# A change to a kernel

A Trainium2 kernel in Tile for eight cores. Each change is traced through the code before it is run; then its result is given, and at the end why.

## The inputs

From the reference program:

~~~python
D_MODEL = 2048
BATCH = 1
SEQ = 256
DEPTH = 1
CHUNK = 64
D_MIX = D_MODEL
D_ATTN = D_MIX // 2
D_POOL = D_MIX - D_ATTN
HEAD_DIM = 128
N_HEADS = D_ATTN // HEAD_DIM
POOL_WINDOWS = (2, 4, 8, 16)
N_POOL_GROUPS = len(POOL_WINDOWS)
POOL_GROUP_DIM = D_POOL // N_POOL_GROUPS
D_FF = ((8 * D_MODEL // 3 + 127) // 128) * 128
Q_BLOCK = 128
N_MOD = 9
D_IN_PROJ = 3 * D_ATTN + N_HEADS + D_POOL
EPS = 1e-6
kernel_name = "hybrid_fox_pool_macaron_block"
_drawn_inputs = setup_float32
def setup_float32(seed: int = 0) -> dict:
    key = jax.random.key(0)
    ks = jax.random.split(key, 20)
    L = DEPTH
    return {
        "x": _nrm(ks[0], (BATCH, SEQ, D_MODEL), 1.0),
        "c": _nrm(ks[1], (BATCH, D_MODEL), 1.0),
        "w_ada": _nrm(ks[2], (L, D_MODEL, N_MOD * D_MODEL), 0.5 * D_MODEL ** -0.5),
        "b_ada": _nrm(ks[3], (L, N_MOD * D_MODEL), 0.02),
        "ffn1_norm_g": 1.0 + _nrm(ks[4], (L, D_MODEL), 0.05),
        "ffn1_w_in": _nrm(ks[5], (L, D_MODEL, 2 * D_FF), D_MODEL ** -0.5),
        "ffn1_w_out": _nrm(ks[6], (L, D_FF, D_MODEL), D_FF ** -0.5),
        "mix_norm_g": 1.0 + _nrm(ks[7], (L, D_MODEL), 0.05),
        "w_in": _nrm(ks[8], (L, D_MODEL, D_IN_PROJ), D_MODEL ** -0.5),
        "b_forget": jax.random.uniform(ks[9], (L, N_HEADS), jnp.float32, 1.0, 4.0),
        "q_norm_g": 1.0 + _nrm(ks[10], (L, HEAD_DIM), 0.05),
        "k_norm_g": 1.0 + _nrm(ks[11], (L, HEAD_DIM), 0.05),
        "pool_w": _nrm(ks[12], (L, N_POOL_GROUPS, POOL_GROUP_DIM, POOL_GROUP_DIM), POOL_GROUP_DIM ** -0.5),
        "pool_scale": 1.0 + _nrm(ks[13], (L, D_POOL), 0.1),
        "w_out": _nrm(ks[14], (L, D_MIX, D_MODEL), D_MIX ** -0.5),
        "ffn2_norm_g": 1.0 + _nrm(ks[15], (L, D_MODEL), 0.05),
        "ffn2_w_in": _nrm(ks[16], (L, D_MODEL, 2 * D_FF), D_MODEL ** -0.5),
        "ffn2_w_out": _nrm(ks[17], (L, D_FF, D_MODEL), D_FF ** -0.5),
        "final_norm_g": 1.0 + _nrm(ks[18], (D_MODEL,), 0.05),
    }
def setup_float32(seed=0):
    import zlib
    import numpy as np
    out = dict(_drawn_inputs(seed))
    spreads = {}
    factors = {'b_ada': 2.884,
     'ffn1_norm_g': 7.48,
     'mix_norm_g': 5.109,
     'q_norm_g': 8.0,
     'k_norm_g': 8.0,
     'pool_scale': 2.864,
     'ffn2_norm_g': 7.303}
    for name, (base, spread) in spreads.items():
        noise = np.random.default_rng([zlib.crc32(name.encode()), seed]).standard_normal(out[name].shape)
        drawn = base * np.exp(spread * noise) if base else spread * noise
        out[name] = __import__('jax').numpy.asarray(drawn.astype(out[name].dtype))
    for name, factor in factors.items():
        out[name] = (out[name] * factor).astype(out[name].dtype)
    return out
def setup_inputs():
    return {k: jnp.asarray(v).astype(jnp.bfloat16) for k, v in setup_float32(0).items()}
~~~

## The kernel

This version passes the check below. Parts that the changes do not touch are left out, as marked.

~~~python
import concourse.bass as bass
from concourse import mybir
BF = mybir.dt.bfloat16
F32 = mybir.dt.float32
I32 = mybir.dt.int32
AF = mybir.ActivationFunctionType
ALU = mybir.AluOpType
AX = mybir.AxisListType
GROUPS = [list(range(8))]
FF = 688
EPS = 1e-6
# ... lines 12 to 18 stand in the diff
        "c": (None, a),
        "w_ada": (None, a, None),
        "ffn1_w_out": (None, a, None),
        "ffn2_w_out": (None, a, None),
        "b_forget": (None, a),
    }
def kernel(tc, ins, outs):
    nc = tc.nc
    out = outs[0]
    V, A, T, P = nc.vector, nc.scalar, nc.tensor, nc.gpsimd
    pid = nc.sync.partition_id()
    grp = pid // 2
    vgrp = nc.vector.partition_id() // 2
    def mm(o, l, r, start, stop):
        return T.matmul(o, l, r, start=start, stop=stop)
    with tc.sbuf_pool(name="const", bufs=1) as cp, tc.sbuf_pool(
        name="wts", bufs=1
    ) as wp, tc.sbuf_pool(name="act", bufs=1) as ap_, tc.psum_pool(
        name="ps", bufs=1
    ) as pp:
        def bank(i, shape=(128, 512), dt=F32, name="bk"):
            return pp.tile(list(shape), dt, name=f"{name}{i}", tag=f"b{i}", bufs=1)
        gath = [
            cp.tile([36, len(g), 512], BF, name=f"gath{i}")
            for i, g in enumerate(AG_GROUPS)
        ]
        rs = [cp.tile([128, 2048], BF, name=f"rs{h}") for h in range(2)]
        hz = [cp.tile([128, 128, 16], BF, name=f"hz{h}") for h in range(2)]
        ofull = [hz[h][:].rearrange("p t k -> p (t k)").rearrange("p (r f) -> p r f", r=8) for h in range(2)]
        shared = [t[:] for t in gath + rs + hz]
        coll = tc.collective(replica_groups=GROUPS, shared_outs=shared, sems=26)
        cc = coll.__enter__()
        nsem = [0]
        def send(dst, src, acquire=None, **pat):
            sem = cc.sems[nsem[0]]
            nsem[0] += 1
            inc = cc.remote_dma_broadcast_einops(dst, src, remote_sem=sem, **pat)
            cc.wait_inc(sem, inc, acquire=[acquire if acquire is not None else dst])
# ... lines 57 to 59 left out
        def wdma(o, i, rate=330.0):
# ... lines 61 to 65 left out
            while j >= 0 and ahead < 2.4:
                ahead += wdmas[j][1]
                j -= 1
            if j >= 0:
                tc.add_manual_dep(
                    d.ins,
                    wdmas[j][0].ins.name,
# ... lines 73 to 79 left out
        xin, zns = [], []
        def load_x(h):
            t = wp.tile([128, 2048], BF, name=f"x{h}", tag="wo", bufs=6)
            zns.append(wp.tile([128, 2048], BF, name=f"zn{h}", tag="wo", bufs=6))
            nc.sync.dma_start(out=t[:], in_=ins["x"][0, h * 128 : h * 128 + 128, :])
            xin.append(t)
        ada_src = ins["w_ada"][0].rearrange("(k p) n -> p k n", p=128)
        ada_w = {}
        def load_ada(c):
            t = wp.tile([128, 2, 2048], BF, name="ada", bufs=3)
            for q in range(4):
                wdma(
                    t[:, :, q * 512 : q * 512 + 512],
                    ada_src[:, :, c * 2048 + q * 512 : c * 2048 + q * 512 + 512],
                )
            ada_w[c] = t
        def load_win(name):
            src = ins[name][0].rearrange("(k p) (two n) -> p k two n", p=128, two=2)
            ts = []
            for k in range(16):
                t = wp.tile([128, 2, FF], BF, name="win", bufs=16)
                for a in range(2):
                    wdma(t[:, a, :], src[:, k, a, bass.ds(pid * FF, FF)])
                ts.append(t)
            return ts
        def load_wo(name):
            src = ins[name][0]
            ts = []
            for o, n in KT:
                t = wp.tile([128, 2048], BF, name="wo", bufs=6)
                for q in range(2):
                    wdma(t[0:n, q * 1024 : q * 1024 + 1024], src[o : o + n, q * 1024 : q * 1024 + 1024])
                ts.append(t)
            return ts
        cv = cp.tile([2, 128], BF, name="cv")
        A.dma_start(out=cv[:], in_=ins["c"][0, :].rearrange("(k p) -> k p", p=128))
# ... lines 116 to 145 stand in the diff
        nc.sync.dma_start(out=bfg[:], in_=ins["b_forget"][0:1, 0:1].to_broadcast([128, 1]))
        gfin = cp.tile([128, 256], BF, name="gfin")
        for b in range(8):
            nc.sync.dma_start(
                out=gfin[b * 16 : b * 16 + 16, :],
                in_=ins["final_norm_g"][b * 256 : b * 256 + 256]
                .unsqueeze(0)
                .to_broadcast([16, 256]),
            )
        vi = cp.tile([128, 128], F32, name="vi")
        P.iota(vi[:], [[1, 128]], base=0, channel_multiplier=-1, allow_small_or_imprecise_dtypes=True)
        ri = cp.tile([36, 1], I32, name="ri")
        P.iota(ri[:], [[0, 1]], base=0, channel_multiplier=1)
        fi = cp.tile([128, 128], F32, name="fi")
        P.iota(fi[:], [[1, 128]], base=1, channel_multiplier=0, allow_small_or_imprecise_dtypes=True)
        vm = cp.tile([128, 128], I32, name="vm")
        P.iota(vm[:], [[1, 128]], base=128, channel_multiplier=-1)
        bi = cp.tile([128, 128], F32, name="bi")
        P.iota(bi[:], [[1, 8], [0, 16]], base=0, channel_multiplier=0, allow_small_or_imprecise_dtypes=True)
        ident = cp.tile([128, 128], BF, name="ident")
        V.tensor_scalar(ident[:], vi[:], 0.0, None, op0=ALU.is_equal)
        rif = cp.tile([36, 1], F32, name="rif")
        V.tensor_scalar(ri[:], ri[:], 3, None, op0=ALU.bitwise_and)
        V.tensor_copy(rif[:], ri[:])
        sel4 = cp.tile([36, 4], BF, name="sel4")
        V.tensor_scalar(sel4[:], fi[0:36, 0:4], -1.0, rif[:, 0:1], op0=ALU.add, op1=ALU.is_equal)
        epsb = cp.tile([128, 1], F32, name="epsb")
        V.memset(epsb[:], EPS)
        def rsqrt(dst, src, n, scale, E=V):
            w = ap_.tile([128, 2, n], F32, name=f"rsq{n}", bufs=4)
            m, t, y = w[:, 0, :], w[:, 1, :], dst
            E.tensor_scalar(m, src, -0.5 * scale, -0.5 * EPS, op0=ALU.mult, op1=ALU.add)
# ... lines 178 to 184 stand in the diff
                    E.scalar_tensor_tensor(y, t, 1.5, y, op0=ALU.add, op1=ALU.mult)
                else:
# ... lines 187 to 231 stand in the diff
                    T.matmul(
                        pa[32 * a : 32 * a + 32, :],
                        cb[:, k, :],
                        ada_w[c][:, k, a * 512 : a * 512 + 512],
                        start=k == 0,
# ... lines 237 to 244 stand in the diff
                    parts[i][0:128:32, 0 : j + 1, :].rearrange("p c f -> p (c f)"),
                    acquire=gath[i][0:32, :, :],
# ... lines 247 to 262 stand in the diff
                if c % 3 == 0:
                    V.tensor_copy(modc[:, c, :], pm[:, j, :])
                elif c % 3 == 1:
                    s = c // 3
                    V.scalar_tensor_tensor(
                        modc[:, c, :], pm[:, j, :], 1.0, gcol[:, s * 16 : s * 16 + 16],
                        op0=ALU.add, op1=ALU.mult,
# ... lines 270 to 278 stand in the diff
                    V.tensor_scalar(
                        h1[h][:, k, :], src, modc[:, 1, k : k + 1], modc[:, 0, k : k + 1],
                        op0=ALU.mult, op1=ALU.add,
                    )
                else:
                    A.activation(
# ... lines 285 to 291 stand in the diff
        def own_x(b):
            px = bank(b, (128, 16, 32), BF, "px")
            for k in range(16):
                T.transpose(px[:, k, :], xo[:, k * 128 : k * 128 + 128], ident[0:32, 0:32])
            V.tensor_copy(x32[:], px[:].rearrange("p k (h t) -> p h t k", h=2))
        def ffn_in(pw, lhs, w, k):
            for (o, n), p in zip(CB, pw):
                mm(p[:, 0 : 2 * n], lhs(k), w[k][:, :, o : o + n], k == 0, k == 15)
        def ffn_act(pw):
            a = ap_.tile([128, FF], BF, name="actv", bufs=2)
            for (o, n), p in zip(CB, pw):
                s = ap_.tile([128, 256], F32, name="silu", bufs=2)
# ... lines 304 to 324 stand in the diff
        def y_tile():
            return ap_.tile([128, 2048], BF, name="y", bufs=2)
        def rs_send(h, y, i):
            c = slice(i * 1024, i * 1024 + 1024)
            send(rs[h][:, c], y[:, c], rearrange="R (S t) f -> S (R t) f", sizes={"t": 16})
        sel16 = cp.tile([128, 16], BF, name="sel16")
# ... lines 331 to 337 stand in the diff
            for k in range(16):
                mm(ps[:, :, k], rs[h][:, k * 128 : k * 128 + 128], sel16[:], True, True)
            V_.tensor_mul(t[:], ps, modc[:, 3 * s + 2, :].unsqueeze(1).to_broadcast([128, 16, 16]))
            V_.tensor_add(x32[:, h], x32[:, h], t[:])
            V_.tensor_mul(q[:], x32[:, h], x32[:, h])
            V_.tensor_reduce(r[:], q[:], axis=AX.X, op=ALU.add)
            return r
        def chain2(h, s, bk, r):
            mm(bk[:, 256:272], ones[:], r[:], True, True)
            rr = ap_.tile([128, 16], F32, name="rr", bufs=2)
            rsqrt(rr[:], bk[:, 256:272], 16, 1.0 / 2048)
            return rr
        def chain3(h, s, rr):
            xs = ap_.tile([128, 16, 16], F32, name="xs", bufs=2)
            hl = ap_.tile([128, 16, 16], BF, name="hl", bufs=2)
            bc = lambda c: modc[:, c, :].unsqueeze(1).to_broadcast([128, 16, 16])
            V.tensor_mul(xs[:], x32[:, h], bc(3 * s + 1))
            V.tensor_mul(xs[:], xs[:], rr[:].unsqueeze(2).to_broadcast([128, 16, 16]))
            V.tensor_add(hl[:], xs[:], bc(3 * s))
            send(
                hz[h][:].rearrange("p t k -> p (t k)").rearrange("p (r f) -> p r f", r=8),
                hl[:].rearrange("p t k -> p (t k)"),
                acquire=hz[h][:],
                repeat="R p f -> S p R f",
            )
        lh1 = [lambda k, h=h: h1[h][:, k, :] for h in range(2)]
        lhh = [lambda k, h=h: hz[h][:, :, k] for h in range(2)]
        wA = [bank(i, name="w") for i in (0, 1, 2)]
        wB = None
# ... lines 367 to 373 stand in the diff
                if wB is None:
                    wB = [bank(i, name="w") for i in (3, 4, 5)]
                ffn_in(wB, lh1[1], win1, kb)
                kb += 1
        aA = ffn_act(wA)
        V.tensor_scalar(vm[:], vm[:], 15, None, op0=ALU.bitwise_and)
        V.tensor_scalar(sel16[:], vm[:, 0:16], 0.0, None, op0=ALU.is_equal)
# ... lines 381 to 391 stand in the diff
            for j in range(4):
# ... lines 393 to 414 stand in the diff
        wdma(wu[:, :, 256:257], msrc[:, :, bass.ds(pid + 3072, 1)])
        qsrc = ins["w_in"][0][:, 0:3072].rearrange("(k p) (three n) -> p k three n", p=128, three=3)
        for k in range(0, 16, 4):
            for i in range(3):
                wdma(wqkv[:, k : k + 4, i, :], qsrc[:, k : k + 4, i, bass.ds(pid * 128, 128)], 180.0)
            wdma(wu[:, k : k + 4, 0:256], msrc[:, k : k + 4, bass.ds(grp * 256 + 3080, 256)])
        wpool = wp.tile([128, 2, 128], BF, name="wpool")
        wdma(
            wpool[:],
            ins["pool_w"][0].rearrange("g (i c) d -> c (g i) d", i=2)[
                :, bass.ds(grp * 2, 2), bass.ds((pid % 2) * 128, 128)
            ],
        )
        wmo = wp.tile([128, 2, 2048], BF, name="wmo", bufs=1)
        for i in range(2):
            for q in range(2):
                wdma(
                    wmo[:, i, q * 1024 : q * 1024 + 1024],
                    ins["w_out"][0, bass.ds(pid * 128 + i * 1024, 128), q * 1024 : q * 1024 + 1024],
                )
        def out_j(y, h, aT, w, j, b):
            o = bank(b, name="o")
            for k in range(6):
                n = KT[k][1]
                mm(o[:], aT[0:n, k, :], w[k][0:n, j * 512 : j * 512 + 512], k == 0, k == 5)
# ... lines 440 to 458 stand in the diff
        cmask = cp.tile([128, 128], BF, name="cmask")
        V.tensor_scalar(cmask[:], vi[:], 0.0, NEG, op0=ALU.is_gt, op1=ALU.mult)
        nb = cp.tile([128, 1], F32, name="nb")
        V.tensor_copy(nb[:], bfg[:])
# ... lines 463 to 472 stand in the diff
        wc = cp.tile([128, 3], F32, name="wc")
        V.tensor_copy(wc[:, 0:1], wt[:, bass.ds(vgrp, 1)])
        V.reciprocal(wc[:, 1:2], wc[:, 0:1])
        V.tensor_scalar(wc[:, 2:3], wc[:, 0:1], -128.0, None, op0=ALU.add)
        band = cp.tile([128, 3, 128], BF, name="band")
        bt = cp.tile([128, 2, 128], F32, name="bt")
        V.tensor_scalar(bt[:, 0, :], vi[:], wc[:, 0:1], None, op0=ALU.is_lt)
        V.scalar_tensor_tensor(bt[:, 0, :], vi[:], 0.0, bt[:, 0, :], op0=ALU.is_ge, op1=ALU.mult)
        V.scalar_tensor_tensor(band[:, 1, :], bt[:, 0, :], wc[:, 1:2], ident[:], op0=ALU.mult, op1=ALU.subtract)
        V.tensor_scalar(bt[:, 1, :], fi[:], wc[:, 0:1], None, op0=ALU.min)
        V.reciprocal(bt[:, 1, :], bt[:, 1, :])
        V.tensor_mul(bt[:, 0, :], bt[:, 0, :], bt[:, 1, :])
        V.tensor_sub(band[:, 0, :], bt[:, 0, :], ident[:])
        V.tensor_scalar(band[:, 2, :], vi[:], wc[:, 2:3], wc[:, 1:2], op0=ALU.is_lt, op1=ALU.mult)
        kT = cp.tile([128, 2, 128], BF, name="kT")
# ... lines 488 to 499 stand in the diff
            z = ap_.tile([128, 4], F32, name="zf", bufs=2)
            for i in range(2):
# ... lines 502 to 508 stand in the diff
            V.tensor_scalar(qk[:, 0, :], pq[:, 0:128], ss[:, 2:3], None, op0=ALU.mult)
            V.tensor_scalar(qk[:, 1, :], pq[:, 128:256], ss[:, 3:4], None, op0=ALU.mult)
            V.scalar_tensor_tensor(z[:, 3:4], z[:, 0:1], 0.0, z[:, 2:3], op0=ALU.max, op1=ALU.add)
            V.tensor_copy(nlf[:, h, 0, :], z[:, 3:4].to_broadcast([128, 128]))
            V.tensor_sub(nlf[:, h, 1, :], z[:, 3:4].to_broadcast([128, 128]), nlf[:, h, 0, :])
            A.activation(uu[:, h, :], pu[:, 0:256], AF.Copy)
            V.tensor_copy(vv[:, h, :], pq[:, 256:384])
            return qk
        def attn2(h, qk, b):
            pt = bank(b, (128, 2, 128), BF, "pqt")
            for i in range(2):
                T.transpose(pt[:, i, :], qk[:, i, :], ident[:])
            qT = ap_.tile([128, 128], BF, name="qT", bufs=2)
            V.tensor_scalar(qT[:], pt[:, 0, :], gq[:, 0:1], None, op0=ALU.mult)
            A.activation(kT[:, h, :], pt[:, 1, :], AF.Copy, scale=gcol[:, 49:50])
            return qT
        def attn3(h, qT, b):
            n = h + 1
            N = 128 * n
            S = bank(b, (128, 256), F32, "S")
            tr2 = tri[:].rearrange("p a b -> p (a b)")
            for lo in range(2):
                mm(S[:, 0:N], nlf[:, 0, lo, :], tr2[:, 0:N], lo == 0, False)
                if h:
                    mm(S[:, 128:256], nlf[:, 1, lo, :], tri[:, 0, :], False, False)
            mm(S[:, N - 128 : N], ident[:], cmask[:], False, False)
# ... lines 535 to 541 stand in the diff
            V.tensor_scalar(pn[:, 0:n, :].rearrange("p a b -> p (a b)"), pr[:, 0:N], st[:, 2:3], None, op0=ALU.mult)
            return pn
        def pool1(h, mixT, b1, b2):
            pp1 = bank(b1, (128, 2, 128), F32, "pp1")
            for i in range(2):
                mm(pp1[:, i, :], uu[:, h, i * 128 : i * 128 + 128], band[:, h, :], True, h == 0)
                if h:
                    mm(pp1[:, i, :], uu[:, 0, i * 128 : i * 128 + 128], band[:, 2, :], False, True)
            pT = ap_.tile([128, 2, 128], BF, name="pT", bufs=2)
            A.activation(pT[:], pp1[:], AF.Copy)
            pp2 = bank(b2, (128, 128), F32, "pp2")
# ... lines 553 to 565 stand in the diff
            V.tensor_copy(mixT[:, 0, :], po[:])
        def mix_out(h, mixT, banks):
            y = y_tile()
            for j in range(4):
# ... lines 570 to 610 stand in the diff
        rg = cp.tile([36, 2], F32, name="rg")
        for hf in range(2):
            V.tensor_scalar(rg[:, hf : hf + 1], rif[:], 2.0, float(hf), op0=ALU.mult, op1=ALU.add)
            V.tensor_scalar(selg[:, hf, :], bi[0:36, :], rg[:, hf : hf + 1], None, op0=ALU.is_equal)
        gate = cp.tile([128, 256], F32, name="gate")
        xf = cp.tile([128, 2, 256], F32, name="xf")
        def to_rows(h, b):
            xc = ap_.tile([128, 2, 8, 16], F32, name="xc", bufs=1)
            V.tensor_copy(xc[:], x32[:, h].rearrange("p t (b j) -> p j b t", j=2))
            pr = bank(b, (128, 256), F32, "rows")
            for j in range(2):
                mm(pr[:, j * 128 : j * 128 + 128], xc[:, j].rearrange("p b t -> p (b t)"), identf[:], True, True)
            V.tensor_copy(xf[:, h, :], pr[:])
        wA = [bank(i, name="w") for i in (0, 1, 2)]
        wB = None
# ... lines 626 to 639 stand in the diff
                    wB = [bank(i, name="w") for i in (3, 4, 5)]
# ... lines 641 to 657 stand in the diff
        def fin_send(h, y):
            send(
                rs[h][:].rearrange("p (r f) -> p r f", r=8), y[:],
                acquire=rs[h][:],
                rearrange="R (S t) (b f) -> S (b t) R f", sizes={"t": 16, "b": 8},
            )
# ... lines 664 to 682 stand in the diff
            V.tensor_add(xf[:, h, :], xf[:, h, :], t[:])
            V.scalar_tensor_tensor(
                junk[:], xf[:, h, :], 1.0, xf[:, h, :], op0=ALU.mult, op1=ALU.mult, accum_out=ss[:, 0:1]
            )
            return bk, ss
        def fin2(h, bk, ss):
            mm(bk[:, 256:257], s2[:], ss[:, 0:1], True, True)
            rsqrt(ss[:, 1:2], bk[:, 256:257], 1, 1.0 / 2048)
            o = ap_.tile([128, 256], BF, name="on", bufs=2)
            V.scalar_tensor_tensor(o[:], xf[:, h, :], ss[:, 1:2], gfin[:], op0=ALU.mult, op1=ALU.mult)
            send(ofull[h], o[:], acquire=hz[h][:], repeat="R (b t) f -> S (R t) b f", sizes={"t": 16})
        def fin3(h):
            for q in range(2):
                c = slice(q * 1024, q * 1024 + 1024)
                (nc.scalar if h and q else nc.sync).dma_start(
                    out=out[0, h * 128 : h * 128 + 128, c],
                    in_=ofull[h][:, q * 4 : q * 4 + 4, :].rearrange("p b f -> p (b f)"),
                )
        out_j(yB, 1, aTB, wo2, 0, 3)
        fA = fin1(0, 6)
        out_j(yB, 1, aTB, wo2, 1, 4)
        out_j(yB, 1, aTB, wo2, 2, 3)
        fin2(0, *fA)
        out_j(yB, 1, aTB, wo2, 3, 4)
        fin_send(1, yB)
        fin3(0)
        fB = fin1(1, 0)
        fin2(1, *fB)
        fin3(1)
        man.__exit__(None, None, None)
        coll.__exit__(None, None, None)
~~~

## The check

Each version is built for the chip and then run in the instruction-level simulator with its race detector on. The run must end, and the outputs must be finite and agree with the reference within bounds. A version can fail by a data race, a semaphore race, a deadlock, NaN or inf, wrong values, a read of memory that it has not written, or a refusal by the build. The simulator fills memory that was never written with NaN and refuses most reads of bytes that still belong to an earlier tile. Tile gives a tile its slot at its first write; tiles of one tag take their slots in the order in which the code first writes them, while other ready work may be reordered; a deadlock over slots is found when the kernel is built. The race detector takes semaphore waits and drains, with what follows from them, as order. Queue order serves between TensorE's matmuls and transposes, except in the row-tile case below; on another engine it does not order a compute instruction's write after an earlier compute instruction's read, whatever the distance. It also counts as data races, when nothing orders them, two engines on one PSUM bank and 32-partition quadrant, reads included; two matmuls from different row tiles of one tiling mode into one bank and quadrant; and two Pool instructions in which different Q7 cores both read or both write the same 16 partitions, the cores being counted from each operand's start partition. A wait on an engine's compute instruction covers its earlier compute instructions. Most reads of SBUF or PSUM bytes last written under another tensor's name are refused, padding included.

## Change 1, to the kernel above

~~~diff
--- before.py
+++ after.py
@@ -12,7 +12,7 @@
 NEG = -1.0e30
 KT = [(0, 128), (128, 128), (256, 128), (384, 128), (512, 128), (640, 48)]
 CB = [(0, 256), (256, 256), (512, 176)]
-AG_GROUPS = [[0, 1], [2], [3, 4], [5], [6, 7], [8]]
+AG_GROUPS = [[0, 1], [2, 3, 4], [5], [6, 7], [8]]
 def input_shard_spec():
     a = ("core_a", "core_b", "hbm")
     return {
@@ -116,30 +116,27 @@
         load_x(0)
         load_ada(0)
         load_ada(1)
-        vecs = cp.tile([52, 128], BF, name="vecs")
+        load_x(1)
+        vecs = cp.tile([51, 128], BF, name="vecs")
         for i, n in enumerate(["ffn1_norm_g", "mix_norm_g", "ffn2_norm_g"]):
-            A.dma_start(
+            nc.sync.dma_start(
                 out=vecs[i * 16 : i * 16 + 16, :],
                 in_=ins[n][0, :].rearrange("(k p) -> k p", p=128),
             )
-        A.dma_start(out=vecs[48:49, :], in_=ins["q_norm_g"][0:1, :])
-        A.dma_start(out=vecs[49:50, :], in_=ins["k_norm_g"][0:1, :])
+        bsrc = ins["b_ada"][0, :].rearrange("(c a f) -> a c f", c=9, a=4)
+        nc.sync.dma_start(out=gath[0][32:36, :, :], in_=bsrc[:, 0:2, :])
+        nc.sync.dma_start(out=vecs[48:49, :], in_=ins["q_norm_g"][0:1, :])
+        nc.sync.dma_start(out=vecs[49:50, :], in_=ins["k_norm_g"][0:1, :])
         nc.sync.dma_start(
             out=vecs[50:51, :], in_=ins["pool_scale"][0:1, bass.ds(pid * 128, 128)]
         )
-        nc.sync.dma_start(
-            out=vecs[51:52, :], in_=ins["pool_scale"][0:1, bass.ds(pid * 128, 128)]
-        )
-        bsrc = ins["b_ada"][0, :].rearrange("(c a f) -> a c f", c=9, a=4)
-        A.dma_start(out=gath[0][32:36, :, :], in_=bsrc[:, 0:2, :])
-        load_x(1)
+        win1 = load_win("ffn1_w_in")
         xo = cp.tile([32, 2048], BF, name="xo")
         for h in range(2):
             nc.sync.dma_start(
                 out=xo[h * 16 : h * 16 + 16, :],
                 in_=ins["x"][0, bass.ds(pid * 16 + h * 128, 16), :],
             )
-        win1 = load_win("ffn1_w_in")
         for i, g in list(enumerate(AG_GROUPS))[1:]:
             nc.sync.dma_start(out=gath[i][32:36, :, :], in_=bsrc[:, g[0] : g[-1] + 1, :])
         bfg = cp.tile([128, 1], BF, name="bfg")
@@ -178,7 +175,7 @@
             E.tensor_scalar(
                 y.bitcast(I32), m.bitcast(I32), -0.5, 519526879.0, op0=ALU.mult, op1=ALU.add
             )
-            for _ in range(3):
+            for _ in range(2):
                 E.tensor_mul(t, y, y)
                 E.tensor_mul(t, t, m)
                 if E is V:
@@ -187,45 +184,47 @@
                     E.tensor_scalar(t, t, 1.5, None, op0=ALU.add)
                     E.tensor_mul(y, y, t)
         zT = [None, None]
+        ssx = cp.tile([128, 2, 4], F32, name="ssx")
         def prep_x(h):
-            ss = ap_.tile([128, 4], F32, name="ssx", bufs=2)
+            ss = ssx[:, h, :]
             zn, x = zns[h], xin[h]
+            A.activation(zn[:, 0:1024], x[:, 0:1024], AF.Square, accum_out=ss[:, 0:1])
+            V.scalar_tensor_tensor(
+                zn[:, 1024:2048], x[:, 1024:2048], 1.0, x[:, 1024:2048],
+                op0=ALU.mult, op1=ALU.mult, accum_out=ss[:, 1:2],
+            )
+            V.tensor_add(ss[:, 2:3], ss[:, 0:1], ss[:, 1:2])
+            rsqrt(ss[:, 3:4], ss[:, 2:3], 1, 1.0 / 2048)
             if h == 0:
-                A.activation(zn[:, 0:1024], x[:, 0:1024], AF.Square, accum_out=ss[:, 0:1])
-                V.scalar_tensor_tensor(
-                    zn[:, 1024:2048], x[:, 1024:2048], 1.0, x[:, 1024:2048],
-                    op0=ALU.mult, op1=ALU.mult, accum_out=ss[:, 1:2],
-                )
-                V.tensor_add(ss[:, 2:3], ss[:, 0:1], ss[:, 1:2])
-                rsqrt(ss[:, 3:4], ss[:, 2:3], 1, 1.0 / 2048)
                 for g in range(2):
                     c = slice(g * 1024, g * 1024 + 1024)
                     V.tensor_scalar(zn[:, c], x[:, c], ss[:, 3:4], None, op0=ALU.mult)
-            else:
-                A.activation(zn[:], x[:], AF.Square, accum_out=ss[:, 2:3])
-                rsqrt(ss[:, 3:4], ss[:, 2:3], 1, 1.0 / 2048, P)
-                for g in range(2):
-                    c = slice(g * 1024, g * 1024 + 1024)
-                    P.tensor_scalar(zn[:, c], x[:, c], ss[:, 3:4], None, op0=ALU.mult)
+        wz = cp.tile([128, 512], BF, name="wz")
+        V.memset(wz[:], 0.5)
+        def warm(n, b):
+            pw = bank(b, name="warm")
+            for _ in range(n):
+                mm(pw[:], ident[:], wz[:], True, True)
         def prep_T(h, banks):
             ts = [bank(b, (128, 8, 128), BF, "zT") for b in banks]
             for k in range(16):
                 T.transpose(ts[k % 2][:, k // 2, :], zns[h][:, k * 128 : k * 128 + 128], ident[:])
             zT[h] = ts
-        prep_x(0)
         pc = bank(5, (128, 2), BF, "pc")
         T.transpose(pc[:], cv[:], ident[0:2, 0:2])
         cact = cp.tile([128, 2], F32, name="cact")
         A.activation(cact[:], pc[:], AF.Silu)
         cb = cp.tile([128, 2, 32], BF, name="cb")
         A.activation(cb[:], cact[:].unsqueeze(2).to_broadcast([128, 2, 32]), AF.Copy)
+        warm(8, 2)
+        prep_x(0)
         prep_T(0, (6, 7))
         parts = {}
         chunk_of = {c: (i, j) for i, g in enumerate(AG_GROUPS) for j, c in enumerate(g)}
         def ada_mm(c, b):
             i, j = chunk_of[c]
             if j == 0:
-                parts[i] = cp.tile([128, 2, 512], BF, name="part", bufs=2)
+                parts[i] = cp.tile([128, 3, 512], BF, name="part", bufs=2)
             pa = bank(b, name="pa")
             for k in range(2):
                 for a in range(4):
@@ -237,8 +236,10 @@
                         stop=k == 1,
                         tile_position=(0, 32 * a),
                     )
-            A.activation(parts[i][:, j, 0:256], pa[:, 0:256], AF.Copy)
-            V.tensor_copy(parts[i][:, j, 256:512], pa[:, 256:512])
+            if c % 2:
+                A.activation(parts[i][:, j, :], pa[:], AF.Copy)
+            else:
+                V.tensor_copy(parts[i][:, j, :], pa[:])
             if j == len(AG_GROUPS[i]) - 1:
                 send(
                     gath[i][0:32, :, :].rearrange("p c f -> p (c f)"),
@@ -247,16 +248,17 @@
                     repeat="R a f -> S (R a) f",
                 )
         ada_mm(0, 0)
+        warm(3, 2)
         ada_mm(1, 1)
-        pv = bank(5, (128, 52), BF, "pv")
-        T.transpose(pv[:], vecs[:], ident[0:52, 0:52])
-        gcol = cp.tile([128, 52], F32, name="gcol")
+        pv = bank(5, (128, 51), BF, "pv")
+        T.transpose(pv[:], vecs[:], ident[0:51, 0:51])
+        gcol = cp.tile([128, 51], F32, name="gcol")
         V.tensor_copy(gcol[:], pv[:])
         prep_x(1)
         modc = cp.tile([128, 9, 16], F32, name="modc")
         def mods(i, b):
             g = AG_GROUPS[i]
-            pm = bank(b, (128, 2, 16), F32, "pm")
+            pm = bank(b, (128, 3, 16), F32, "pm")
             for j, c in enumerate(g):
                 for q in range(4):
                     mm(pm[:, j, q:16:4], gath[i][:, j, q * 128 : q * 128 + 128], sel4[:], True, True)
@@ -270,9 +272,10 @@
                     )
                 else:
                     V.tensor_scalar(modc[:, c, :], pm[:, j, :], 1.0 if c == 5 else 0.5, None, op0=ALU.mult)
+        warm(12, 0)
         mods(0, 2)
         h1 = [hz[h][:].rearrange("p t k -> p (t k)").rearrange("p (k t) -> p k t", k=16) for h in range(2)]
-        def modulate(h):
+        def modulate(h, between=lambda k: None):
             for k in range(16):
                 src = zT[h][k % 2][:, k // 2, :]
                 if k % 2 == 0:
@@ -285,7 +288,12 @@
                         h1[h][:, k, :], src, AF.Identity,
                         scale=modc[:, 1, k : k + 1], bias=modc[:, 0, k : k + 1],
                     )
-        modulate(0)
+                between(k)
+        def z_second(k):
+            if k % 2 and k < 8:
+                c = slice(k // 2 * 512, k // 2 * 512 + 512)
+                A.activation(zns[1][:, c], xin[1][:, c], AF.Copy, scale=ssx[:, 1, 3:4])
+        modulate(0, z_second)
         wo1 = load_wo("ffn1_w_out")
         load_ada(2)
         x32 = cp.tile([128, 2, 16, 16], F32, name="x32")
@@ -304,21 +312,24 @@
                 A.activation(s[:, 0:n], p[:, 0:n], AF.Silu)
                 V.tensor_mul(a[:, o : o + n], s[:, 0:n], p[:, n : 2 * n])
             return a
-        def ffn_T(a, b):
-            pt = bank(b, (128, 6, 128), BF, "pt")
+        def ffn_T1(a, b):
+            pt = bank(b, (128, 3, 128), BF, "pt")
             aT = ap_.tile([128, 6, 128], BF, name="actT", bufs=2)
-            for i, (o, n) in enumerate(KT):
-                T.transpose(pt[0:n, i, :], a[:, o : o + n], ident[:])
-                if i == 1:
-                    A.activation(aT[:, 0:2, :], pt[:, 0:2, :], AF.Copy)
-                if i == 3:
-                    V.tensor_copy(aT[:, 2:4, :], pt[:, 2:4, :])
-            A.activation(aT[:, 4, :], pt[:, 4, :], AF.Copy)
-            V.tensor_copy(aT[0:48, 5, :], pt[0:48, 5, :])
+            for i in range(3):
+                T.transpose(pt[:, i, :], a[:, i * 128 : i * 128 + 128], ident[:])
+            A.activation(aT[:, 0:3, :], pt[:], AF.Copy)
             return aT
-        def evac(y, j, p):
+        def ffn_T2(a, aT, b):
+            pt = bank(b, (128, 3, 128), BF, "pt")
+            for i in range(3, 6):
+                o, n = KT[i]
+                T.transpose(pt[0:n, i - 3, :], a[:, o : o + n], ident[:])
+            V.tensor_copy(aT[:, 3:5, :], pt[:, 0:2, :])
+            V.tensor_copy(aT[0:48, 5, :], pt[0:48, 2, :])
+        def evac(y, how, p, j=None):
+            j = how if j is None else j
             o = y[:, j * 512 : j * 512 + 512]
-            if j % 2:
+            if how % 2:
                 V.tensor_copy(o, p)
             else:
                 A.activation(o, p, AF.Copy)
@@ -331,7 +342,7 @@
         ones = cp.tile([128, 128], F32, name="ones")
         def chain1(h, s, bk):
             V_ = V
-            t = ap_.tile([128, 16, 16], F32, name="t3", bufs=2)
+            t = ap_.tile([128, 16, 16], F32, name="t3", bufs=1)
             q = ap_.tile([128, 16, 16], F32, name="sq", bufs=2)
             r = ap_.tile([128, 16], F32, name="red", bufs=2)
             ps = bk[:, 0:256].rearrange("p (t k) -> p t k", k=16)
@@ -367,7 +378,7 @@
         kb = 0
         for k in range(16):
             ffn_in(wA, lh1[0], win1, k)
-            if k == 2:
+            if k == 5:
                 prep_T(1, (3, 4))
                 modulate(1)
             if k >= 6 and k % 3 != 2:
@@ -381,11 +392,17 @@
         V.memset(ones[:], 1.0)
         s2 = cp.tile([128, 128], F32, name="s2")
         V.tensor_scalar(s2[:], vm[:], 0.0, None, op0=ALU.is_equal)
-        for _ in range(2):
-            ffn_in(wB, lh1[1], win1, kb)
-            kb += 1
-        aTA = ffn_T(aA, 7)
-        own_x(7)
+        def fill1(n):
+            nonlocal kb
+            for _ in range(n):
+                if kb < 16:
+                    ffn_in(wB, lh1[1], win1, kb)
+                    kb += 1
+        fill1(3)
+        aTA = ffn_T1(aA, 7)
+        fill1(1)
+        ffn_T2(aA, aTA, 6)
+        fill1(1)
         oA = [bank(i, name="o") for i in (0, 1, 2, 6)]
         def out_k(o, aT, w, k):
             n = KT[k][1]
@@ -393,22 +410,23 @@
                 mm(o[j][:], aT[0:n, k, :], w[k][0:n, j * 512 : j * 512 + 512], k == 0, k == 5)
         for k in range(6):
             out_k(oA, aTA, wo1, k)
-            if k < 3 and kb < 16:
-                ffn_in(wB, lh1[1], win1, kb)
-                kb += 1
+            if k < 2:
+                fill1(1)
         yA = y_tile()
         for j in range(4):
             evac(yA, j, oA[j][:])
             if j % 2:
                 rs_send(0, yA, j // 2)
-        while kb < 16:
-            ffn_in(wB, lh1[1], win1, kb)
-            kb += 1
+        fill1(16)
         load_ada(3)
         load_ada(4)
+        own_x(5)
         ada_mm(2, 7)
         aB = ffn_act(wB)
-        aTB = ffn_T(aB, 7)
+        ada_mm(3, 6)
+        aTB = ffn_T1(aB, 7)
+        ada_mm(4, 0)
+        ffn_T2(aB, aTB, 6)
         wqkv = wp.tile([128, 16, 3, 128], BF, name="wqkv")
         wu = wp.tile([128, 16, 257], BF, name="wu")
         msrc = ins["w_in"][0].rearrange("(k p) n -> p k n", p=128)
@@ -440,19 +458,16 @@
             evac(y, j, o[:])
         yB = y_tile()
         out_j(yB, 1, aTB, wo1, 0, 3)
+        out_j(yB, 1, aTB, wo1, 1, 4)
         mods(1, 5)
-        ada_mm(3, 7)
         cA = bank(6, name="chain")
         rA = chain1(0, 0, cA)
-        out_j(yB, 1, aTB, wo1, 1, 4)
+        out_j(yB, 1, aTB, wo1, 2, 3)
+        rrA = chain2(0, 0, cA, rA)
         rs_send(1, yB, 0)
-        rrA = chain2(0, 0, cA, rA)
-        out_j(yB, 1, aTB, wo1, 2, 3)
-        ada_mm(4, 7)
+        chain3(0, 1, rrA)
         out_j(yB, 1, aTB, wo1, 3, 4)
         rs_send(1, yB, 1)
-        mods(2, 5)
-        chain3(0, 1, rrA)
         tri = cp.tile([128, 2, 128], BF, name="tri")
         V.tensor_scalar(tri[:, 0, :], vi[:], 0.0, None, op0=ALU.is_ge)
         V.memset(tri[:, 1, :], 1.0)
@@ -463,10 +478,6 @@
         gq = cp.tile([128, 1], F32, name="gq")
         V.tensor_scalar(gq[:], gcol[:, 48:49], 128.0**-0.5, None, op0=ALU.mult)
         load_ada(5)
-        cB = bank(6, name="chain")
-        rB = chain1(1, 0, cB)
-        rrB = chain2(1, 0, cB, rB)
-        chain3(1, 1, rrB)
         wt = cp.tile([128, 4], F32, name="wt")
         for g in range(4):
             V.memset(wt[:, g : g + 1], float(2 << g))
@@ -488,12 +499,12 @@
         vv = cp.tile([128, 2, 128], BF, name="vv")
         uu = cp.tile([128, 2, 256], BF, name="uu")
         nlf = cp.tile([128, 2, 2, 128], BF, name="nlf")
-        def qkvu(h, b0, b1):
-            pq, pu = bank(b0, name="pq"), bank(b1, (128, 257), F32, "pu")
-            for k in range(16):
+        def qkvu_banks(b0, b1):
+            return bank(b0, name="pq"), bank(b1, (128, 257), F32, "pu")
+        def qkvu(h, pq, pu, k0, k1):
+            for k in range(k0, k1):
                 mm(pq[:, 0:384], lhh[h](k), wqkv[:, k, :, :].rearrange("p a f -> p (a f)"), k == 0, k == 15)
                 mm(pu[:], lhh[h](k), wu[:, k, :], k == 0, k == 15)
-            return pq, pu
         def attn1(h, pq, pu):
             ss = ap_.tile([128, 4], F32, name="ssq", bufs=2)
             junk = ap_.tile([128, 2, 128], F32, name="junk", bufs=2)
@@ -502,7 +513,7 @@
                 A.activation(junk[:, i, :], pq[:, i * 128 : i * 128 + 128], AF.Square, accum_out=ss[:, i : i + 1])
             V.tensor_scalar(z[:, 0:1], pu[:, 256:257], nb[:, 0:1], -1.0, op0=ALU.add, op1=ALU.mult)
             V.scalar_tensor_tensor(z[:, 1:2], z[:, 0:1], -1.0, z[:, 0:1], op0=ALU.mult, op1=ALU.max)
-            rsqrt(ss[:, 2:4], ss[:, 0:2], 2, 1.0 / 128, P if h else V)
+            rsqrt(ss[:, 2:4], ss[:, 0:2], 2, 1.0 / 128)
             A.activation(z[:, 2:3], z[:, 1:2], AF.Exp, scale=-1.0)
             A.activation(z[:, 2:3], z[:, 2:3], AF.Ln, bias=1.0)
             qk = ap_.tile([128, 2, 128], BF, name="qk", bufs=2)
@@ -535,7 +546,7 @@
             mm(S[:, 0:N], qT[:], kT[:, 0:n, :].rearrange("p a b -> p (a b)"), False, True)
             st = ap_.tile([128, 4], F32, name="st", bufs=2)
             V.tensor_reduce(st[:, 0:1], S[:, 0:N], axis=AX.X, op=ALU.max, negate=True)
-            pr = ap_.tile([128, 256], F32, name="pr", bufs=2)
+            pr = ap_.tile([128, 256], F32, name="pr", bufs=1)
             A.activation(pr[:, 0:N], S[:, 0:N], AF.Exp, bias=st[:, 0:1], accum_out=st[:, 1:2])
             V.reciprocal(st[:, 2:3], st[:, 1:2])
             pn = ap_.tile([128, 2, 128], BF, name="pn", bufs=2)
@@ -553,13 +564,16 @@
             for i in range(2):
                 mm(pp2[:], wpool[:, i, :], pT[:, i, :], i == 0, i == 1)
             A.activation(mixT[:, 1, :], pp2[:], AF.Copy, scale=gcol[:, 50:51])
-        def attn4(h, pn, mixT, b1, b2):
+        def attn4(h, pn, b1):
             n = h + 1
             ppt = bank(b1, (128, 2, 128), BF, "ppt")
             for i in range(n):
                 T.transpose(ppt[:, i, :], pn[:, i, :], ident[:])
             pnT = ap_.tile([128, 2, 128], BF, name="pnT", bufs=2)
             V.tensor_copy(pnT[:, 0:n, :], ppt[:, 0:n, :])
+            return pnT
+        def attn5(h, pnT, mixT, b2):
+            n = h + 1
             po = bank(b2, (128, 128), F32, "po")
             for i in range(n):
                 mm(po[:], vv[:, i, :], pnT[:, i, :], i == 0, i == n - 1)
@@ -570,41 +584,53 @@
                 o = bank(banks[j % len(banks)], name="o")
                 for k in (1, 0):
                     mm(o[:], mixT[:, k, :], wmo[:, k, j * 512 : j * 512 + 512], k == 1, k == 0)
-                evac(y, j, o[:])
+                evac(y, j if h else 0, o[:], j)
                 if j % 2:
                     rs_send(h, y, j // 2)
         def mix_tile():
             return ap_.tile([128, 2, 128], BF, name="mixT", bufs=2)
-        pqA, puA = qkvu(0, 0, 1)
+        pqA, puA = qkvu_banks(0, 1)
+        qkvu(0, pqA, puA, 0, 6)
+        cB = bank(6, name="chain")
+        rB = chain1(1, 0, cB)
+        qkvu(0, pqA, puA, 6, 10)
+        rrB = chain2(1, 0, cB, rB)
+        chain3(1, 1, rrB)
         load_ada(6)
         load_ada(7)
         win2 = load_win("ffn2_w_in")
-        ada_mm(5, 7)
-        load_ada(8)
-        wo2 = load_wo("ffn2_w_out")
+        qkvu(0, pqA, puA, 10, 16)
         qkA = attn1(0, pqA, puA)
-        pqB, puB = qkvu(1, 2, 3)
+        pqB, puB = qkvu_banks(2, 3)
         qTA = attn2(0, qkA, 4)
         pnA = attn3(0, qTA, 5)
         mA = mix_tile()
         pool1(0, mA, 4, 6)
+        qkvu(1, pqB, puB, 0, 5)
+        ptA = attn4(0, pnA, 4)
+        qkvu(1, pqB, puB, 5, 8)
+        attn5(0, ptA, mA, 6)
+        ada_mm(5, 7)
+        load_ada(8)
+        wo2 = load_wo("ffn2_w_out")
+        qkvu(1, pqB, puB, 8, 16)
         qkB = attn1(1, pqB, puB)
-        attn4(0, pnA, mA, 4, 6)
         mix_out(0, mA, (0, 1, 4, 5))
+        ada_mm(6, 6)
         qTB = attn2(1, qkB, 7)
+        ada_mm(7, 5)
+        mods(2, 0)
         pnB = attn3(1, qTB, 2)
         mB = mix_tile()
         pool1(1, mB, 7, 3)
-        ada_mm(6, 6)
-        ada_mm(7, 6)
-        attn4(1, pnB, mB, 7, 3)
-        mods(3, 6)
-        mix_out(1, mB, (0, 1, 4, 5))
         cA = bank(6, name="chain")
         rA = chain1(0, 1, cA)
-        mods(4, 7)
+        ptB = attn4(1, pnB, 7)
         rrA = chain2(0, 1, cA, rA)
+        mods(3, 2)
+        attn5(1, ptB, mB, 3)
         chain3(0, 2, rrA)
+        mix_out(1, mB, (0, 1, 4, 5))
         identf = cp.tile([128, 128], F32, name="identf")
         V.tensor_scalar(identf[:], vi[:], 0.0, None, op0=ALU.is_equal)
         selg = cp.tile([36, 2, 128], BF, name="selg")
@@ -626,14 +652,15 @@
         kb = 0
         for k in range(16):
             ffn_in(wA, lhh[0], win2, k)
-            if k == 0:
+            if k == 2:
                 cB = bank(6, name="chain")
                 rB = chain1(1, 1, cB)
-            if k == 1:
+            if k == 5:
                 rrB = chain2(1, 1, cB, rB)
                 chain3(1, 2, rrB)
-            if k == 3:
+            if k == 9:
                 to_rows(0, 7)
+            if k == 12:
                 to_rows(1, 7)
             if k >= 6 and k % 3 != 2:
                 if wB is None:
@@ -641,17 +668,23 @@
                 ffn_in(wB, lhh[1], win2, kb)
                 kb += 1
         aA = ffn_act(wA)
-        for _ in range(2):
-            ffn_in(wB, lhh[1], win2, kb)
-            kb += 1
-        aTA = ffn_T(aA, 7)
+        def fill2(n):
+            nonlocal kb
+            for _ in range(n):
+                if kb < 16:
+                    ffn_in(wB, lhh[1], win2, kb)
+                    kb += 1
+        fill2(3)
+        aTA = ffn_T1(aA, 7)
+        fill2(1)
+        ffn_T2(aA, aTA, 6)
+        fill2(1)
         ada_mm(8, 7)
         oA = [bank(i, name="o") for i in (0, 1, 2, 6)]
         for k in range(6):
             out_k(oA, aTA, wo2, k)
-            if k < 3 and kb < 16:
-                ffn_in(wB, lhh[1], win2, kb)
-                kb += 1
+            if k < 2:
+                fill2(1)
         yA = y_tile()
         for j in range(4):
             evac(yA, j, oA[j][:])
@@ -664,19 +697,18 @@
         fin_send(0, yA)
         pg = bank(7, (128, 256), F32, "pg")
         for hf in range(2):
-            mm(pg[:], selg[:, hf, :], gath[5][:, 0, hf * 256 : hf * 256 + 256], hf == 0, hf == 1)
+            mm(pg[:], selg[:, hf, :], gath[4][:, 0, hf * 256 : hf * 256 + 256], hf == 0, hf == 1)
         V.tensor_scalar(gate[:], pg[:], 0.5, None, op0=ALU.mult)
-        while kb < 16:
-            ffn_in(wB, lhh[1], win2, kb)
-            kb += 1
+        fill2(16)
         aB = ffn_act(wB)
-        aTB = ffn_T(aB, 7)
+        aTB = ffn_T1(aB, 7)
+        ffn_T2(aB, aTB, 6)
         yB = y_tile()
         def fin1(h, b):
             bk = bank(b, name="fin")
             for r in range(8):
                 mm(bk[:, 0:256], ident[:], rs[h][:, r * 256 : r * 256 + 256], r == 0, r == 7)
-            t = ap_.tile([128, 256], F32, name="t3", bufs=2)
+            t = ap_.tile([128, 256], F32, name="t3", bufs=1)
             junk = ap_.tile([128, 256], F32, name="junk", bufs=2)
             ss = ap_.tile([128, 2], F32, name="ssf", bufs=2)
             V.tensor_mul(t[:], bk[:, 0:256], gate[:])
~~~

### Trace

1. The hunks in order.
- `AG_GROUPS`: six groups become five; chunk 8 moves to `gath[4]`.
- Loads: most move to `nc.sync`; `vecs` shrinks from 52 rows to 51 and the second `pool_scale` row goes; `win1` loads earlier.
- `rsqrt`: 3 rounds become 2.
- `prep_x`: one path for the statistics of both halves, kept in a persistent `ssx`; new `wz`, `warm`; `prep_x(0)` moves later.
- `ada_mm`: `parts` of 3 chunks, one engine evacuates each chunk.
- `pv`, `gcol`: 52 become 51 columns. `pm` is 3 chunks wide.
- `modulate`: gains `between`; `z_second` writes `zns[1]`.
- `ffn_T` splits into `ffn_T1`, `ffn_T2`; `evac` gains `how`; `t3` and `pr` drop to one buffer.
- FFN1: `prep_T(1)` at k 5, `fill1`, `own_x(5)`, and `ada_mm` on banks 7, 6, 0.
- Mixer: `qkvu` by ranges, `attn4` and `attn5` split, chains and mods moved.
- FFN2: `fill2`, moved `to_rows`, `gath[4]` for the gate.

2. Is every chunk computed, sent and read under its new index? The groups are 0:[0,1], 1:[2,3,4], 2:[5], 3:[6,7], 4:[8]. The last chunks are `ada_mm(1,1)`, `ada_mm(4,0)`, `ada_mm(5,7)`, `ada_mm(7,5)`, `ada_mm(8,7)`, and each issues its send. `mods(1,5)` follows chunk 4, `mods(2,0)` chunk 5, `mods(3,2)` chunk 7. `chain1(0,0)` needs modc 2, `chain3(0,1)` needs 3 and 4, `chain1(0,1)` needs 5, and `chain3(0,2)` needs 6 and 7; each follows its `mods`. The gate reads `gath[4][:, 0, ...]`, chunk 8. Visible sends number 5 + 8 + 4 + 2 + 2 = 21, against `sems=26`.

3. Are both halves of x normalised in full? `z_second` acts at k = 1, 3, 5, 7 with starts 0, 512, 1024, 1536, so all 2048 columns are written. Its scale `ssx[:, 1, 3:4]` comes from `rsqrt` in `prep_x(1)`, written before `modulate(0, z_second)`. `prep_T(1, (3, 4))` reads `zns[1]` at k 5 of the later loop. Tile orders the Square scratch writes before the rewrite, as they share a tile.

4. Are two Newton rounds enough? The bit-trick guess is off by about 3.4 percent; rounds give about 1.7e-3 and then about 5e-6. That is far below bf16 rounding, so the values hold.

5. The warm matmuls write bank 2 with 8 and 3 matmuls and bank 0 with 12. `ident` and `wz` are written by `V.tensor_scalar` and `V.memset` first. Nothing reads the products. `mods(0, 2)` takes b2 after the warm tile, and `wA` takes b0 after `warm(12, 0)`; all writers are TensorE, and slot release orders the tiles.

6. Does `own_x(5)` hang? Bank 5 holds `wB[2]`, and `own_x(5)` stands before `aB = ffn_act(wB)`, the reader that frees it. The transposes into `px` lack a slot until then. `ffn_act(wB)` needs only the finished `fill1(16)` matmuls and free `actv` and `silu` slots; it does not read `px`. Other ready work may be scheduled ahead of the blocked writer, and the order within tag b5 stays `wB[2]`, `px`, `pm`. No cycle follows.

7. Other banks: `ffn_T2(aA, aTA, 6)` follows zT and precedes `oA[3]`; `ada_mm(3, 6)` follows the evacuation of `oA[3]`; `ffn_T2(aB, aTB, 6)` follows that. In the mixer, b6 carries cB, pp2, po, pa, cA, each consumed before the next in code order. b5 carries S, o, pa, o; b0 carries pq, o, pm, o. In FFN2, b6 goes from cB to pt to `oA[3]` to pt to fin. Nothing circular appears.

8. Fill counts: the k loop advances `kb` at 6, 7, 9, 10, 12, 13, 15, seven times. Then 3, 1, 1, 1, 1 give 14 and `fill1(16)` ends at 16. `fill2` counts the same. Start and stop land on k 0 and 15.

9. Slots: `ada` has 3 buffers. Chunks 3 and 4 follow chunks 0 and 1; 5 follows 2; 6 and 7 follow 3 and 4; `load_ada(8)` follows the traced `ada_mm(5,7)`. Tag "wo" first takes x0, x1, zn0, zn1, then `wo1`; the last `wo1` tile waits for `prep_T(1)`, which does not need it. The left-out `wdma` lines tie a load to earlier loads only, as far as printed.

10. Remote overwrites: `chain3(1, 1)` sends into `hz[1]` after `chain1(1, 0)` has received every core's `rs_send(1, ...)`, which follows that core's `lh1[1]` reads. `chain3(0, 2)` likewise stands behind every core's `mix_out(0)`, after `qkvu(0)`. The acquired waits close these.

11. Space: `parts` grows by 2 x 1024 = 2048 bytes and `wz` adds 1024; `t3` and `pr` each give back 1024. Growth is about 1 KiB per partition, and the total cannot be formed.

12. The `pv` transpose: `T.transpose(pv[:], vecs[:], ident[0:51, 0:51])` writes 51 bf16 elements per partition. Every row 0 to 50 of `vecs` is loaded: 0 to 47, 48, 49, 50. Is an odd run harmless? The Trainium skill's PSUM page says a PE transpose of 2-byte elements writes aligned 4-byte words in pairs, and an odd count pairs the last element with zero. Element 50 starts at byte 100, and the write covers bytes 100 to 103 while the operand ends at byte 102. So the instruction writes two bytes beyond its access pattern.

13. The other transposes have even runs: `pc` 2, `px` 32, zT 128, `pt` 128, `ppt` 128. The removed block loaded `pool_scale` a second time into row 51, which no printed reader uses: `gcol` is read at columns up to 50. Its effect was to make this run 52, even. The stray two bytes lie in b5's padding, and `V.tensor_copy(gcol[:], pv[:])` reads only 51 elements, so the values would be right if the instruction is accepted. The hazard is that the write does not match its pattern, which a build check on transpose outputs would reject.

14. Weighing: schedule, banks, slots and values all close. The odd transpose is met on every schedule and breaks the pairing that the PSUM write needs; the dropped padding row has no other use. A refusal of that instruction by the build is the likeliest first failure. If it is accepted, the riskiest remaining access is `own_x(5)`, closed by `ffn_act(wB)` being ready without it.

Verdict before the run: the build refuses it (chance of passing: 35 in 100).

### Result

The version deadlocked.

~~~text
concourse.bass_interp.DeadlockException: Deadlock detected!
Tile px5_609 (needed by I-610, InstMatmult from kernel.py::303) is waiting for a slot of tag 'b5' of pool 'ps' (bufs=1); all of that tag's slots are held by w5_459.
Tile silu_645 (needed by I-646, InstActivation from kernel.py::312) is waiting for a slot of tag 'silu' (without tag= or offset=, a tile's tag is its name) of pool 'act' (bufs=2); all of that tag's slots are held by silu_639, silu_642.
Tile ada_812 (needed by I-813, InstDMACopy from kernel.py::61) is waiting for a slot of tag 'ada' (without tag= or offset=, a tile's tag is its name) of pool 'wts' (bufs=3); all of that tag's slots are held by ada_391, ada_599, ada_604.
If the tiles on a line above must be live at the same time, raise bufs= for their tag or give some of them another tag.
Core 0, ins I-611, InstMatmult from kernel.py::303 deadlocked waiting for instruction I-610, InstMatmult from kernel.py::303 to start in instruction I-611
Core 0, ins I-612, InstMatmult from kernel.py::303 deadlocked waiting for instruction I-610, InstMatmult from kernel.py::303 to start in instruction I-612
Core 0, ins I-614, InstMatmult from kernel.py::303 deadlocked waiting for instruction I-611, InstMatmult from kernels/tile_own_4
~~~

## Trying a fix

I-610, the first transpose of `own_x(5)`, needs tag b5, which w5_459 (`wB[2]`) holds. Its last reader, the third `V.tensor_mul` of `ffn_act(wB)`, stands later in the code. Step 6 expected that reader to pass ahead, but the Vector copy of `px` into `x32` stands before all three multiplies. Queued behind it, they free neither silu_639 nor silu_642, so silu_645 finds no slot and w5_459 stays held. ada_812 is likely a consequence: ada_391, chunk 2, awaits `ada_mm(2, 7)`, behind the transposes on TensorE. The last line is cut. The change set this off by moving `own_x` to bank 5. A repair can supply a bank whose readers stand earlier: bank 7 is released by the `ffn_T1(aA, 7)` evacuation, and the new position can stay. No other printed bank reuse precedes its holder's last reader.

~~~diff
--- before.py
+++ after.py
@@ -421,5 +421,5 @@
         load_ada(3)
         load_ada(4)
-        own_x(5)
+        own_x(7)
         ada_mm(2, 7)
         aB = ffn_act(wB)
~~~

Tag b7 then runs pt, px, pa of chunk 2, pt, each read out before the next first write in code order; `px` takes 1024 bytes of the 2048-byte bank. Vector can copy `px` and go on to the multiplies that release `wB`. No tile is added. Faults the deadlock may have hidden remain possible: the 51-column transpose of `vecs`, the space total, or an order in a left-out line. These weigh more than the bank choice. Chance of passing: 73 in 100.

The patched version passed the check.

The pass confirms that bank 7 serves `own_x` at its new place; the patched version was not run on a chip. It does not show the order on VectorE, which the try inferred from the code. The patch cures the fault and adds no wait beyond slot reuse. It gives up the separate bank, so chunk 2's matmuls wait for the copy of `px`. `own_x(5)` placed after `aB = ffn_act(wB)` is another possible place, not run.

## Why change 1 failed

The deciding rule, read from the code and borne out by the message and the repair, is this: where `tc.manual_schedule()` fixes the order of the engines, as here, a tile's first write must not stand ahead of the reads that free its only slot when those reads sit, on their engine, behind an instruction that needs the new tile. Before the change, `own_x(7)` took a bank whose previous holder had its last reader in `ffn_T`, written just before it.

On a chip. The build stops while the instructions are being ordered, so no program exists and nothing reaches a chip.

The trace in hindsight. Step 6 found the place and let it go: "Other ready work may be scheduled ahead of the blocked writer ... No cycle follows." It looked at what `ffn_act(wB)` reads, and missed that the `V.tensor_copy` of `px` in `own_x` stands ahead of the multiplies on VectorE. Its "free `actv` and `silu` slots" passed over the third pass, which needs the first pass's slot back, and that slot is freed by the first of those multiplies.

Step 14's "schedule, banks, slots and values all close" and "closed by `ffn_act(wB)` being ready without it" repeat the error. Step 7's "Nothing circular appears" speaks of the other banks, and for them it holds: the patched version keeps those uses.

Steps 12 and 13 worked out the odd transpose's two stray bytes correctly, but the refusal that steps 13 and 14 predicted rests on no printed rule. The patched version keeps the 51-column transpose and passes the check.

Step 9 counted the `ada` buffers rightly, but chunk 2's release depended on the stuck work. The recounts of steps 2, 8 and 11 hold.

To carry over. When a change moves a tile to a tag whose slots are all held, such as a PSUM bank with `bufs=1`, check whether the reads that free its slot stand before the tile's first write in the code. If they stand after it and `tc.manual_schedule()` fixes their engine's order, do not rely on reordering to lift them past instructions of the same engine that need the new tile.
